# A change to a kernel

A Trainium2 kernel in raw Bass. Each change is traced through the code before it is run; then its result is given, and at the end why.

## The inputs

From the reference program:

~~~python
D_MODEL = 2048
BATCH = 1
SEQ = 256
DEPTH = 2
CHUNK = 64
EPS = 1e-6
N_BRANCH = 3
BRANCH_WIDTH = D_MODEL // 2
S5_WIDTH = BRANCH_WIDTH
S5_GROUP = 16
S5_GROUPS = S5_WIDTH // S5_GROUP
S5_STATE = 64
S5_BLOCK = 128
SSD_INNER = BRANCH_WIDTH
SSD_HEAD_DIM = 64
SSD_HEADS = SSD_INNER // SSD_HEAD_DIM
SSD_GROUPS = 2
SSD_STATE = 128
SSD_CONV = 4
SSD_CONV_DIM = SSD_INNER + 2 * SSD_GROUPS * SSD_STATE
ATT_HEAD_DIM = 64
ATT_HEADS = BRANCH_WIDTH // ATT_HEAD_DIM
ATT_KV_HEADS = 4
ATT_REP = ATT_HEADS // ATT_KV_HEADS
ATT_WIDTH = ATT_HEADS * ATT_HEAD_DIM
ATT_KV_WIDTH = ATT_KV_HEADS * ATT_HEAD_DIM
WINDOW = 128
WINDOW_CHUNKS = WINDOW // CHUNK
ROT_DIM = ATT_HEAD_DIM // 4
ROPE_THETA = 500000.0
IN_SIZES = (S5_WIDTH, S5_WIDTH, SSD_INNER, SSD_CONV_DIM, SSD_HEADS,
            ATT_WIDTH, ATT_KV_WIDTH, ATT_KV_WIDTH, ATT_WIDTH, N_BRANCH * D_MODEL)
D_IN = sum(IN_SIZES)
kernel_name = "hybrid_s5_ssd_swa_gated_trunk"
~~~

The reference program's inputs, by name, type and shape:

~~~text
x: float32 [1, 256, 2048]
norm_w: float32 [2, 2048]
w_in: float32 [2, 2048, 13328]
s5_a_re: float32 [2, 64, 64]
s5_a_im: float32 [2, 64, 64]
s5_b_re: float32 [2, 64, 64, 16]
s5_b_im: float32 [2, 64, 64, 16]
s5_c_re: float32 [2, 64, 16, 64]
s5_c_im: float32 [2, 64, 16, 64]
s5_d: float32 [2, 1024]
s5_log_dt: float32 [2, 64]
s5_w_glu: float32 [2, 1024, 1024]
s5_b_glu: float32 [2, 1024]
ssd_conv_w: float32 [2, 4, 1536]
ssd_conv_b: float32 [2, 1536]
ssd_dt_bias: float32 [2, 16]
ssd_a_log: float32 [2, 16]
ssd_d: float32 [2, 16]
ssd_norm_w: float32 [2, 1024]
att_q_norm: float32 [2, 64]
att_k_norm: float32 [2, 64]
att_sinks: float32 [2, 16]
w_branch: float32 [2, 3, 1024, 2048]
w_out: float32 [2, 2048, 2048]
~~~

## The kernel

This version passes the check below. Parts that the changes do not touch are left out, as marked.

~~~python
import math
from contextlib import ExitStack
import numpy as np
import concourse.bass as bass
from concourse import mybir
F32 = mybir.dt.float32
F32R = mybir.dt.float32r
ALU = mybir.AluOpType
ACT = mybir.ActivationFunctionType
AX = mybir.AxisListType
P = 128
D_MODEL, TOK, DEPTH = 2048, 256, 2
KT = D_MODEL // P
# ... lines 14 to 20 left out
PAIR = 2048
RAW, SPLIT = 2, 2
N_BC, N_KV, N_U, N_IN, N_GATE = 0, 4, 8, 16, 48
N_SG, N_GLU, N_BR, N_OUT, N_LAYER = 96, 104, 108, 132, 148
# ... lines 25 to 49 left out
def constants():
# ... lines 51 to 60 left out
    rot = np.zeros((P, P))
# ... lines 62 to 91 left out
    def mark(self, ins, name):
        self.seen.append(name)
        ins.then_inc(self.sem, 1)
        return ins
# ... lines 96 to 100 left out
def program(nc, x, norm_w, params, consts, bdense, stream, xs_out, order):
    with ExitStack() as ctx:
        def sem(name):
            return ctx.enter_context(nc.semaphore(name))
# ... lines 105 to 115 left out
        raw = sb("raw", [P, RAW, PAIR])
# ... lines 117 to 150 left out
        xc = sb("xc", [P, TOK])
        tt = sb("tt", [P, TOK])
        xdt = sb("xdt", [P, 2, 2, 64])
        m1 = sb("m1", [P, 3, P])
        ex = sb("ex", [P, 384])
        stt_ = sb("stt", [P, 384])
        sc = sb("sc", [P, 384])
        pr = sb("pr", [P, 384])
        pt = sb("pt", [P, 384])
        qn = sb("qn", [P, TOK])
        qh = sb("qh", [P, TOK])
        rq = sb("rq", [P, TOK])
        rv = sb("rv", [P, TOK])
# ... lines 164 to 170 left out
        small = sb("small", [P, 16])
        gt = sb("gt", [P, 4, TOK])
# ... lines 173 to 197 left out
        gin = al("gin", [P, 2, 2, TOK])
# ... lines 199 to 203 left out
        by = ctx.enter_context(nc.psum_tensor("by", [P, 512], F32))
        b4 = ctx.enter_context(nc.psum_tensor("b4", [P, 512], F32))
        b5 = ctx.enter_context(nc.psum_tensor("b5", [P, 512], F32))
        b6 = ctx.enter_context(nc.psum_tensor("b6", [P, 512], F32))
        b7 = ctx.enter_context(nc.psum_tensor("b7", [P, 512], F32))
        ps_s5 = bs[:, 0:256]
        ps_ssd = by[:, 0:256]
        ps_att = by[:, 256:512]
        gscr = nc.dram_tensor("gscr", [3 * KT, P, TOK], F32)
        kscr = nc.dram_tensor("kscr", [2, P, TOK], F32)
        landed = [sem(f"landed{i}") for i in range(RAW)]
        hi_done = sem("hi_done")
        lo_done = sem("lo_done")
        pair_done = sem("pair_done")
        spilled = [sem(f"spilled{i}") for i in range(4)]
# ... lines 219 to 227 left out
        gate_in = [sem(f"gate_in{i}") for i in range(2)]
# ... lines 229 to 242 left out
                s = Steps(sem({"P": "pe", "V": "vec", "A": "act", "G": "pool"}[e] + {"L": "_layer", "M": "_mix", "S": "_s5"}[kind]),
                          None if order is None else order[kind + e])
                steps[kind + e] = s
        LP, LV, LA, LG = (steps["L" + e] for e in "PVAG")
        MP, MV, MA, MG = (steps["M" + e] for e in "PVAG")
        SP, SV, SA, SGp = (steps["S" + e] for e in "PVAG")
        def C(name, w=None):
            a, n = CC[name]
            return cst[:, a:a + (w or n)]
# ... lines 252 to 254 left out
        class Where:
            def __init__(self, e):
                self.e, self.b = e, {}
            def layer(self, L):
                for s in (LP, LV, LA, LG):
                    self.b[s] = self.e.snap((L + 2) * s.n)
            def tile(self, L, I, c):
                for s in (MP, MV, MA, MG):
                    self.b[s] = self.e.snap((L * 8 + I * 2 + (c + 2)) * s.n)
            def s5(self, L, I, more):
                for s in (SP, SV, SA, SGp):
                    self.b[s] = self.e.snap((L * 8 + I + (more + 2)) * s.n)
            def last_tile(self, L):
                for s in (MP, MV, MA, MG, SP, SV, SA, SGp):
                    self.b[s] = self.e.snap((L * 8 + 9) * s.n)
            def wait(self, s, name, back=0):
                self.e.wait_ge(s.sem, self.b[s] + (s.place(name) - back * s.n))
            def settle(self):
                self.e.sem_inc(passed, 1)
        block = ctx.enter_context(nc.Block())
        @block.sync
        def _(e):
            for q in range(4):
                e.dma_start(proj[:, 4 * q:4 * q + 4, :], x[:, 4 * q:4 * q + 4, :]).then_inc(x_in[q], 16)
                if q == 0:
                    e.dma_start(nw[:, 0:DEPTH, :], norm_w).then_inc(nw_in, 16)
            for j in range(RAW):
# ... lines 282 to 295 stand in the diff
        def _(e):
            W = Where(e)
            for s in (LG, MG, SGp):
                e.sem_inc(s.sem, 2 * s.n)
            e.sem_inc(x_out, 64)
            e.sem_inc(x_sum, 1)
            def sum_squares(first, tile, known):
                e.wait_ge(x_sq, first)
                e.wait_ge(x_sum, first)
                W.settle()
                e.tensor_tensor(ssum[:], ssum[:], tile, ALU.add).then_inc(x_sum, 1)
            e.memset(nw[:, DEPTH, :], 1.0).then_inc(nw_pad, 1)
# ... lines 308 to 313 left out
            def s5_tile(L, I, more, between):
# ... lines 315 to 320 left out
                def turns(j):
# ... lines 322 to 326 left out
                    if j == 2 and more:
                        W.wait(MG, "end")
                    W.settle()
                    SGp.mark(e.tensor_scalar(tA[:], C("iota"), cur5[:, j:1 + j], ROUND, ALU.mult, ALU.add), f"ta{j}")
                    SGp.mark(e.tensor_scalar(tB[:], C("iota"), cur5[:, 4 + j:5 + j], 0.0, ALU.mult, ALU.add), f"tb{j}")
                    W.wait(SGp, f"ta{j}")
                    W.settle()
# ... lines 334 to 337 left out
                    W.settle()
                    SGp.mark(e.tensor_scalar(tA[:], C("iota"), cur5[:, 8 + j:9 + j], 0.0, ALU.mult, ALU.add), f"te{j}")
# ... lines 340 to 342 left out
                    W.settle()
# ... lines 344 to 347 left out
                W.settle()
# ... lines 349 to 352 left out
                for r in range(2):
                    SGp.mark(e.tensor_tensor(bz[:, r], bd[:, r * 64:r * 64 + 64].unsqueeze(1).broadcast_to([P, 8, 64]),
                                             C("bmask").unsqueeze(2).broadcast_to([P, 8, 64]), ALU.mult), f"bz{r}")
# ... lines 356 to 367 left out
            with e.Fori(0, DEPTH) as L:
                W.layer(L)
                lw = e.snap(L * N_LAYER + RAW + 2)
                e.wait_ge(lo_done, lw)
# ... lines 372 to 385 left out
                with e.Fori(0, 4) as I:
                    def mixer_tile(c):
# ... lines 388 to 391 left out
                        W.wait(MA, "end", 2)
                        W.wait(MG, "end", 1)
                        cc = cur[:, c, :]
# ... lines 395 to 399 left out
                        W.wait(MG, "cur4a")
                        W.settle()
                        MG.mark(e.tensor_scalar(cc[:, 27:28], cc[:, 27:28], 0.5, 0.0, ALU.mult, ALU.add), "cur4")
                        if c == 0:
                            W.wait(MP, "A3_1", 1)
# ... lines 405 to 412 left out
                        W.wait(MG, "vcur")
# ... lines 414 to 417 left out
                e.wait_ge(pair_done, e.snap(L * N_LAYER + N_OUT + SPLIT))
# ... lines 419 to 434 left out
        def _(e):
# ... lines 436 to 441 left out
            def hi(nb, j):
                if isinstance(nb, int):
                    e.wait_ge(landed[j % RAW], 16 * (j // RAW + 1))
                    e.wait_ge(pair_done, nb + (j + 1))
                else:
                    e.wait_ge(landed[j % RAW], nb[1] + 16 * (j // RAW))
                    e.wait_ge(pair_done, nb[0] + (j + 1))
                e.activation(w_hi[:, j % SPLIT, :], raw[:, j % RAW, :], ACT.Copy).then_inc(hi_done, 1)
# ... lines 450 to 453 left out
            def inv_sqrt(S_, name, out, logs, v, wait):
                wait()
                S_.mark(e.activation(logs, v, ACT.Ln), name + "_ln")
                W.wait(S_, name + "_ln")
                S_.mark(e.activation(out, logs, ACT.Exp, scale=-0.5), name + "_r")
# ... lines 459 to 465 left out
            with e.Fori(0, DEPTH) as L:
                W.layer(L)
                e.wait_ge(pair_done, e.snap(L * N_LAYER + SPLIT))
# ... lines 469 to 471 left out
                inv_sqrt(LA, "rs", rstd[:], sv[:, 1, :], sv[:, 0, :], lambda: W.wait(LV, "rs_v"))
                nb = start(L, 0)
                for n in range(16):
                    hi(nb, n + 2)
                    if n == 0:
                        e.wait_ge(par_in, e.snap((L + 1) * 16))
                        LA.mark(e.activation(sp[:, 0, :], PR("log_dt", 0, ST), ACT.Exp), "s5_dt")
                        LA.mark(e.activation(sd[:, 6, 0:16], PR("a_log", 0, 16), ACT.Exp), "exp_a")
                        LA.mark(e.activation(wdt_hi[:], PR("w_dt", 0, KT * 16).rearrange("p (k c) -> p k c", k=KT), ACT.Copy), "wdt_hi")
                        LA.mark(e.activation(bgh[:], PR("b_glu", 0, BT), ACT.Copy, scale=0.5), "bgh")
                        W.wait(LV, "s5_ax")
                        LA.mark(e.activation(sp[:, 2, :], sp[:, 1, :], ACT.Tanh, scale=0.5), "s5_tanh")
                    if n == 1:
                        W.wait(LV, "turn_abs")
                        LA.mark(e.activation(sp[:, 5, :], sp[:, 3, :], ACT.Sin, scale=TWO_PI / 2), "s5_sin")
                        LA.mark(e.activation(sp[:, 6, :], sp[:, 4, :], ACT.Sin, scale=-TWO_PI / 2, bias=C("half_pi")), "s5_cos")
                    if n == 5:
                        W.wait(LV, "dt_abs")
                        LA.mark(e.activation(sd[:, 2, :], sd[:, 1, :], ACT.Exp, scale=-1.0), "dt_exp")
# ... lines 491 to 493 left out
                    if 4 <= n < 8:
# ... lines 495 to 498 left out
                        LA.mark(e.activation(bt[:], kk[:, 2, 0:TOK] if t % 2 == 0 else kk[:, 2, TOK:], ACT.Tanh, scale=0.5), f"bc_tanh{t}")
                    if n == 8:
                        inv_sqrt(LA, "k", kk[:, 0, :], kk[:, 1, :], kk[:, 3, :], lambda: W.wait(LV, "k_v"))
                    if n == 13:
                        W.wait(LV, "k_fin")
                        e.dma_start(kscr.rearrange("a p t -> p a t"), kt[:]).then_inc(k_out, 16)
                        LA.mark(e.activation(small[:, 12:13], C("half_pi"), ACT.Copy), "prep_end")
                def sines(j):
                    W.wait(SGp, f"frac{j}")
                    W.wait(SV, f"q2_{j + 2}" if j < 2 else f"q2_{j - 2}", 1 if j < 2 else 0)
                    SA.mark(e.activation(tab[:, j % 2, 1, :], frac[:, j % 2, :], ACT.Sin, scale=TWO_PI), f"sin{j}")
                    W.wait(SA, f"cos{j - 1}" if j else "cos3", 0 if j else 1)
                    SA.mark(e.activation(zabs[:], frac[:, j % 2, :], ACT.Abs), f"abs{j}")
                    W.wait(SA, f"abs{j}")
                    SA.mark(e.activation(tab[:, j % 2, 0, :], zabs[:], ACT.Sin, scale=-TWO_PI, bias=C("half_pi")), f"cos{j}")
# ... lines 514 to 516 left out
                def gelu_tanh():
                    W.wait(SV, "g5b")
                    SA.mark(e.activation(t5[:], t5[:], ACT.Tanh, scale=GELU), "g5t")
                with e.Fori(0, 4) as I:
                    nb = start(L, N_IN, I, 8)
                    W.s5(L, I, 0)
                    for s in range(8):
                        hi(nb, s + 2)
                        if s == 0:
                            sines(0)
                            sines(1)
                        if s == 2:
                            sines(2)
                        if s == 4:
                            sines(3)
                        if s == 7:
                            gelu_square()
# ... lines 534 to 590 stand in the diff
                            if t == 3:
                                att_exp(0)
# ... lines 593 to 611 stand in the diff
                                W.settle()
                                MA.mark(e.activation(ys[:, bass.ds(i + AG, 1), :], proj[:, bass.ds(i + Q, 1), :], ACT.Copy), "end")
                W.last_tile(L)
                W.wait(SV, "s5g2")
                W.wait(MV, "end")
                W.wait(MP, "A3_1")
                W.wait(SGp, "end")
                for s in range(4):
                    e.wait_ge(spilled[s], e.snap((L * 12 + 13) * 16))
                nb = start(L, N_SG)
                def sg_tanh(j):
# ... lines 623 to 625 left out
                    LA.mark(e.activation(tsg[:, j % 2], proj[:, SG + 2 * j:SG + 2 * j + 2, :], ACT.Tanh, scale=0.5), f"sg_t{j}")
                def glu_hi(j):
                    W.wait(LV, f"glu_y{j}")
                    LA.mark(e.activation(ys[:, SG + 2 * j:SG + 2 * j + 2, :], proj[:, 2 * j:2 * j + 2, :], ACT.Copy), f"glu_hi{j}")
                for n in range(12):
                    hi(nb, n + 2)
                    if n == 0:
                        LA.mark(e.activation(g2_hi[:], proj[:, 0:BT, :], ACT.Copy), "g2_hi")
# ... lines 634 to 639 left out
                    if n == 5:
                        inv_sqrt(LA, "ssd", acc[:, 0, :], nrm[:, 1, :], nrm[:, 0, :], lambda: W.wait(LV, "ssd_v"))
                    if n in (6, 7):
                        for q in range(2 * n - 12, 2 * n - 10):
                            W.wait(LV, f"ssd_w{q}")
                            LA.mark(e.activation(ys[:, XS + 2 * q:XS + 2 * q + 2, :], proj[:, Z + 2 * q:Z + 2 * q + 2, :], ACT.Copy), f"ssd_hi{q}")
                    if n == 7:
                        sg_tanh(0)
                    if n >= 8:
# ... lines 649 to 652 left out
                        for a in range(2):
                            m = 2 * j + a
                            LA.mark(e.activation(tg[:, j % 2, a, :], mm[:, n % 2, a * 256:a * 256 + 256], ACT.Tanh, scale=0.25,
                                                 bias=bgh[:, m:m + 1]), f"glu_t{m}")
                        if j < 3:
                            sg_tanh(j + 1)
                        if j:
                            glu_hi(j - 1)
                glu_hi(3)
                W.wait(LV, "glu_lo3")
# ... lines 663 to 671 stand in the diff
                            if u % 3 == 2:
                                m = u // 3
                                e.wait_ge(merged, e.snap((L * 16 + I * 8 + (m + 1))))
                                W.settle()
                                e.activation(h_hi[:, bass.ds(I * 8 + m, 1), :], acc[:, m % 2, :], ACT.Copy).then_inc(merged_hi, 1)
                with e.Fori(0, 4) as I:
                    nb = start(L, N_OUT, I, 4)
                    for j in range(4):
                        hi(nb, j + 2)
                        e.wait_ge(x_new, e.snap(L * 16 + I * 4 + (j + 1)))
                        W.settle()
# ... lines 683 to 685 left out
        def _(e):
            W = Where(e)
            for s in (LV, MV, SV):
                e.sem_inc(s.sem, 2 * s.n)
            e.sem_inc(lo_done, RAW)
            e.sem_inc(summed, 5)
            def lo(nb, j):
                e.wait_ge(hi_done, nb + (j + 1))
                e.tensor_tensor(w_lo[:, j % SPLIT, :], raw[:, j % RAW, :], w_hi[:, j % SPLIT, :].bitcast(F32),
                                ALU.subtract).then_inc(lo_done, 1)
# ... lines 696 to 699 left out
            def newton(S, nm, y, t, v):
                W.wait(S_A[S], nm + "_r")
                S.mark(tt_(t, y, y, ALU.mult), nm + "_n1")
                W.wait(S, nm + "_n1")
                S.mark(tt_(t, t, v, ALU.mult), nm + "_n2")
                W.wait(S, nm + "_n2")
                S.mark(e.tensor_scalar(t, t, -0.5, 1.5, ALU.mult, ALU.add), nm + "_n3")
                W.wait(S, nm + "_n3")
                S.mark(tt_(y, y, t, ALU.mult), nm + "_n4")
                W.wait(S, nm + "_n4")
            S_A = {LV: LA, MV: MA}
# ... lines 711 to 715 left out
            lo(0, 0)
            lo(0, 1)
            e.wait_ge(const_in, 16)
            with e.Fori(0, DEPTH) as L:
# ... lines 720 to 810 left out
                def conv(dst, src, wcol, S_, nm):
                    S_.mark(e.tensor_scalar(dst, src, wcol(3), wcol(4), ALU.mult, ALU.add), nm + "0")
                    for sft in range(1, 4):
                        W.wait(S_, nm + f"{sft - 1}")
# ... lines 815 to 896 left out
                def s5_halves(I, more):
                    bu = b4[:].rearrange("p (a b) -> p a b", a=2)
                    p2 = prod2[:]
                    def back(j):
# ... lines 901 to 903 left out
                        W.wait(SP, f"C{j - 2}" if j >= 2 else f"C{j + 2}", 0 if j >= 2 else 1)
# ... lines 905 to 931 left out
                    def out():
                        W.wait(SP, "C3")
                        SV.mark(e.scalar_tensor_tensor(y5[:], u, cur5[:, 16:17], ps_s5, ALU.mult, ALU.add), "y5")
# ... lines 935 to 989 left out
                e.wait_ge(lo_done, e.snap(L * N_LAYER + N_GATE + 2 + RAW))
                W.settle()
                with e.Fori(0, 4) as I:
                    nb = e.snap(L * N_LAYER + N_GATE + I * 12)
# ... lines 994 to 996 left out
                    for c in range(2):
                        W.tile(L, I, c)
                        i = I * 2 + c
                        cc = cur[:, c, :]
                        def slot(k):
                            return flat(proj[:, bass.ds(i + k, 1), :])
                        def st_make(h):
                            W.wait(MA, f"ex{h}")
                            W.wait(MP, "ys0" if h else "ys1", 0 if h else 1)
                            MV.mark(tt_(stt_[:], ex[:], flat(gm[:, bass.ds(I // 2, 1), :]), ALU.mult), f"ST{h}")
                        def att_scores(h):
                            W.wait(MP, f"A1_{h}")
                            W.wait(MA, "pes0" if h else "pes1", 0 if h else 1)
                            MV.mark(e.scalar_tensor_tensor(sc[:], b7[:, 0:384], HD ** -0.5, C("amask"), ALU.mult, ALU.add), f"sc{h}")
                            W.wait(MV, f"sc{h}")
                            W.wait(MV, f"den{h ^ 1}", 0 if h else 1)
                            MV.mark(e.tensor_reduce(small[:, 0:1], sc[:, 0:128], AX.X, ALU.max), f"mx0{h}")
                            MV.mark(e.tensor_reduce(small[:, 1:2], sc[:, 128:384], AX.X, ALU.max), f"mx1{h}")
                            W.wait(MV, f"mx1{h}")
                            MV.mark(e.tensor_scalar(small[:, 2:4], small[:, 0:2], cc[:, 24 + h:25 + h], -1.0, ALU.max, ALU.mult), f"nm{h}")
                        def att_sum(h):
                            W.wait(MA, f"pes{h}")
                            MV.mark(tt_(small[:, 6:8], small[:, 6:8], small[:, 4:6], ALU.add), f"den{h}")
                            W.wait(MV, f"den{h}")
                            W.wait(MA, "pn10" if h else "pn11", 0 if h else 1)
                            MV.mark(e.reciprocal(small[:, 10:12], small[:, 6:8]), f"rden{h}")
                        for t in range(6):
                            s = 6 * c + t
                            e.wait_ge(pair_done, nb + (s + 3))
                            e.wait_ge(spilled[s % 4], sb0 + 16 * (s // 4))
                            MV.mark(tt_(gt[:, s % 4, :], mm[:, s % 2, 0:256], rstd[:], ALU.mult), f"gt{t}")
                            if t == 0:
# ... lines 1029 to 1042 stand in the diff
                                W.wait(MP, "xT")
                                W.wait(MP, "ys1", 1)
                                W.wait(MG, "cur1")
# ... lines 1046 to 1107 stand in the diff
                            if t == 5:
                                W.wait(MP, "A3_1")
                                MV.mark(e.scalar_tensor_tensor(slot(Q), ps_att, 0.5, ta[:], ALU.mult, ALU.mult), "yatt")
                                W.wait(MA, "end")
                                MV.mark(tt_(flat(ys[:, bass.ds(i + Q, 1), :]), slot(Q),
                                            flat(ys[:, bass.ds(i + AG, 1), :]).bitcast(F32), ALU.subtract), "end")
                W.last_tile(L)
                W.wait(MP, "A3_1")
                W.wait(SGp, "end")
                W.wait(MG, "end")
                nb = e.snap(L * N_LAYER + N_SG)
# ... lines 1119 to 1122 left out
                for n in range(12):
# ... lines 1124 to 1128 left out
                    lo(nb, n + 2)
# ... lines 1130 to 1132 left out
                    if n == 5:
                        for s in range(4):
                            e.wait_ge(spilled[s], e.snap((L * 12 + 13) * 16))
                            W.settle()
# ... lines 1137 to 1161 left out
                W.settle()
                with e.Fori(0, 2) as I:
                    nb = e.snap(L * N_LAYER + N_BR + I * 12)
# ... lines 1165 to 1167 left out
                    for j in range(12):
                        e.wait_ge(pair_done, nb + (j + 3))
                        e.wait_ge(gate_in[j % 2], gb + 16 * (j // 2))
# ... lines 1171 to 1211 left out
        def _(e):
# ... lines 1213 to 1220 left out
            def pair(nb, j, before=None):
                e.wait_ge(lo_done, nb + (j + 1 + RAW))
# ... lines 1223 to 1229 left out
            def units(nb, j, sides, before=None):
                e.wait_ge(lo_done, nb + (j + 1 + RAW))
# ... lines 1232 to 1241 left out
            with e.Fori(0, DEPTH) as L:
# ... lines 1243 to 1250 left out
                for n in range(16):
                    if n in (6, 7):
                        e.wait_ge(lo_done, nb + (n + 1 + RAW))
# ... lines 1254 to 1332 left out
                W.settle()
                with e.Fori(0, 4) as I:
                    nb = e.snap(L * N_LAYER + N_GATE + I * 12)
                    W.s5(L, I, 4)
                    bu, cs = s5_products(I, 4)
                    for c in range(2):
                        W.tile(L, I, c)
                        i = I * 2 + c
                        def diff(h):
                            W.wait(MA, f"m1_{h}2")
                            W.wait(MA, f"ex{h ^ 1}", 0 if h else 1)
                            if not h:
                                W.wait(MV, "xdt")
                            e.matmul(b6[:, 0:256], m1[:, 0, :], C("tri"), start=True, stop=False)
                            e.matmul(b6[:, 128:256], m1[:, 1, :], C("tri", P), start=False, stop=True)
                            MP.mark(e.matmul(b6[:, 256:384], m1[:, 2, :], C("tri", P), start=True, stop=True), f"diff{h}")
                        def ssd_y(h):
# ... lines 1350 to 1353 left out
                            e.matmul(ps_ssd[rows, :], xdt[:, 0, h, :], stt_[:, 0:256], start=True, stop=False)
                            MP.mark(e.matmul(ps_ssd[rows, 128:256], xdt[:, 1, h, :], stt_[:, 256:384], start=False, stop=True), f"ys{h}")
                        def a1(h):
                            W.wait(MV, f"sc{h ^ 1}", 0 if h else 1)
                            if not h:
                                W.wait(MV, "qh")
                                W.wait(MG, "vcur")
# ... lines 1361 to 1363 left out
                            e.matmul(b7[:, 0:128], qh[rows, 0:P], kcur[rows, 0:P], start=True, stop=True)
                            MP.mark(e.matmul(b7[:, 128:384], qh[rows, P:TOK], kcur[rows, :], start=True, stop=True), f"A1_{h}")
                        def a2(h):
                            W.wait(MA, f"pn1{h}")
                            W.wait(MA, f"pt{h ^ 1}", 0 if h else 1)
                            for q in range(3):
                                ins = e.transpose(b5[:, q * P:q * P + P], pr[:, q * P:q * P + P], C("ident"))
                            MP.mark(ins, f"A2_{h}")
                        def a3(h):
                            W.wait(MA, f"pt{h}")
                            W.wait(MV, "yv")
                            rows = slice(64 * h, 64 * h + 64)
                            e.matmul(ps_att[rows, :], vcur[:, 0, :], pt[:, 0:256], start=True, stop=False)
                            MP.mark(e.matmul(ps_att[rows, 128:256], vcur[:, 1, :], pt[:, 256:384], start=False, stop=True), f"A3_{h}")
                        def halfway(t):
                            def stage(q):
                                if q == 2 and t == 1:
                                    W.wait(MA, "q_sq")
                                    W.wait(MV, "q_s", 1)
                                    W.wait(MV, "sc1", 1)
# ... lines 1384 to 1390 stand in the diff
                            s = 6 * c + t
                            pair(nb, s, halfway(t))
                            if t == 1:
                                W.wait(MV, "xc")
                                W.wait(MA, "ex1", 1)
                                for a in range(2):
                                    ins = e.transpose(b6[:, a * P:a * P + P], xc[:, a * P:a * P + P], C("ident"))
# ... lines 1398 to 1405 stand in the diff
                                diff(1)
                            if t == 4:
                                a2(0)
                                ssd_y(1)
                            if s == 0:
# ... lines 1411 to 1427 stand in the diff
                                a3(1)
                W.last_tile(L)
                nb = e.snap(L * N_LAYER + N_SG)
                for n in range(12):
                    if n < 8:
                        pair(nb, n)
                    else:
                        if n == 8:
                            W.wait(LV, "g2_lo")
                        units(nb, n, [(g2_hi, g2_lo)] * 2)
                    if 2 <= n < 6:
                        q = n - 2
                        W.wait(LA, f"ssd_sq{q}")
                        for a in range(2):
                            ins = e.matmul(b4[:, 0:256], C("ones"), ssq[:, q % 2, a * 256:a * 256 + 256],
# ... lines 1443 to 1448 left out
                W.settle()
                with e.Fori(0, 2) as I:
                    nb = e.snap(L * N_LAYER + N_BR + I * 12)
# ... lines 1452 to 1454 left out
                W.settle()
                with e.Fori(0, 4) as I:
                    nb = e.snap(L * N_LAYER + N_OUT + I * 4)
# ... lines 1458 to 1467 left out
INPUTS = ("x", "norm_w", "params", "consts", "bdense", "stream")
def lay_out(i):
    f = np.float32
    def tiles(a, n):
        return a.reshape(DEPTH, n, P).transpose(0, 2, 1)
    def states(a):
        return a.reshape(DEPTH, ST, 2, S5_STATE).transpose(0, 2, 3, 1).reshape(DEPTH, P, ST)
    def rows(a):
        return np.broadcast_to(a[:, None, :], (DEPTH, P, a.shape[1]))
    w_in = i["w_in"].reshape(DEPTH, KT, P, -1)
# ... lines 1478 to 1483 left out
    par = {
        "a_re": states(i["s5_a_re"]), "a_im": states(i["s5_a_im"]),
        "log_dt": states(np.broadcast_to(i["s5_log_dt"][:, :, None], (DEPTH, S5_GROUPS, S5_STATE))),
        "s5_d": tiles(i["s5_d"], BT), "b_glu": tiles(i["s5_b_glu"], BT),
        "conv": np.concatenate([i["ssd_conv_w"], i["ssd_conv_b"][:, None]], 1).reshape(DEPTH, 5, 12, P).transpose(0, 3, 2, 1)
        .reshape(DEPTH, P, 60),
        "ssd_norm": tiles(i["ssd_norm_w"], BT),
        "ssd_d": tiles(np.repeat(i["ssd_d"], HD, axis=1), BT),
        "q_norm": np.tile(i["att_q_norm"], (1, 2))[:, :, None], "k_norm": np.tile(i["att_k_norm"], (1, 2))[:, :, None],
        "dt_bias": rows(i["ssd_dt_bias"]), "a_log": rows(i["ssd_a_log"]), "sinks": rows(i["att_sinks"]),
        "w_dt": w_in[:, :, :, at["dt"]:at["dt"] + 16].transpose(0, 2, 1, 3).reshape(DEPTH, P, KT * 16),
        "c_re": i["s5_c_re"].reshape(DEPTH, ST, 2, 16, 64).transpose(0, 2, 4, 1, 3).reshape(DEPTH, P, ST * 16),
        "c_im": i["s5_c_im"].reshape(DEPTH, ST, 2, 16, 64).transpose(0, 2, 4, 1, 3).reshape(DEPTH, P, ST * 16),
    }
    params = np.empty((DEPTH, P, NPP), f)
    for n, (a, w) in PP.items():
        params[:, :, a:a + w] = par[n]
    b = np.stack([i["s5_b_re"], i["s5_b_im"]], 3)
    bdense = b.reshape(DEPTH, BT, 8, S5_STATE, 2, S5_GROUP).transpose(0, 1, 2, 5, 4, 3).reshape(DEPTH, BT, P, 2 * S5_STATE)
    stream = np.empty((DEPTH, N_LAYER, P, PAIR), f)
    def full(n, w4, col):
        stream[:, n] = w4[:, :, :, col:col + P].transpose(0, 2, 1, 3).reshape(DEPTH, P, PAIR)
    def unit(n, a, w4, col):
        stream[:, n, :, a * 1024:a * 1024 + 1024] = w4[:, :, :, col:col + P].transpose(0, 2, 1, 3).reshape(DEPTH, P, 1024)
# ... lines 1508 to 1512 left out
    for at_pair, n in ((N_U, "u"), (N_SG, "sg"), (N_IN, "z"), (N_IN + 8, "xs"), (N_IN + 16, "q"), (N_IN + 24, "ag")):
        for m in range(BT):
            full(at_pair + m, w_in, at[n] + m * P)
    for m in range(KT):
        for k, br in enumerate(BRANCHES):
            full(N_GATE + 3 * m + k, w_in, at["gates"] + br * D_MODEL + m * P)
    glu = i["s5_w_glu"].reshape(DEPTH, BT, P, BW)
    for m in range(BT):
        unit(N_GLU + m // 2, m % 2, glu, m * P)
    for m in range(KT):
        for k, br in enumerate(BRANCHES):
            u = 3 * m + k
            unit(N_BR + u // 2, u % 2, i["w_branch"][:, br].reshape(DEPTH, BT, P, D_MODEL), m * P)
# ... lines 1526 to 1536 stand in the diff
    return args + [nc.dram_tensor("out_0", (DEPTH + 1, P, KT, TOK), F32, kind="ExternalOutput").ap()]
def kernel(**inputs):
    import concourse.bacc as _bacc
    from concourse.bass_utils import run_bass_kernel_spmd as _run
    arrays = lay_out({k: np.asarray(v) for k, v in inputs.items()})
    order = None
    for _ in range(2):
        nc = _bacc.Bacc("TRN2", target_bir_lowering=False, num_devices=1)
        order = program(nc, *declare(nc, arrays), order)
    r = _run(nc, [{f"in_{n}": arrays[n] for n in INPUTS}], core_ids=[0])
    y = r.results[0]["out_0"][DEPTH]
    return np.ascontiguousarray(y.transpose(1, 0, 2).reshape(D_MODEL, TOK).T)[None]
~~~

## The check

Each version is built for the chip and then run in the instruction-level simulator with its race detector on. The run must end, and the outputs must be finite and agree with the reference within bounds. A version can fail by a data race, a semaphore race, a deadlock, NaN or inf, wrong values, a read of memory that it has not written, or a refusal by the build. The simulator fills memory that was never written with NaN and refuses most reads of bytes that still belong to an earlier tile.

## Change 1, to the kernel above

~~~diff
--- before.py
+++ after.py
@@ -282,14 +282,41 @@
                 e.dma_start(raw[:, j, :], stream[j]).then_inc(landed[j], 16)
                 if j == 0:
                     e.dma_start(cst[:], consts).then_inc(const_in, 16)
-            with e.Fori(0, DEPTH * N_LAYER // RAW - 1) as I:
-                nb = e.snap(I * RAW)
-                for j in range(RAW):
-                    e.wait_ge(lo_done, nb + (j + 1 + RAW))
-                    e.dma_start(raw[:, j, :], stream[nb + (j + RAW)]).then_inc(landed[j], 16)
-            for j in range(2):
-                e.wait_ge(lo_done, DEPTH * N_LAYER + j + 1)
-                e.dma_start(raw[:, j, :], stream[j]).then_inc(landed[j], 16)
+            W = Where(e)
+            def load(nb, j):
+                e.wait_ge(lo_done, nb + (j + 1 + RAW))
+                e.dma_start(raw[:, j % RAW, :], stream[nb + (j + RAW)]).then_inc(landed[j % RAW], 16)
+            with e.Fori(0, DEPTH) as L:
+                with e.Fori(0, N_GATE // 2 + 1) as I:
+                    nb = e.snap(L * N_LAYER + I * 2)
+                    for j in range(2):
+                        load(nb, j)
+                with e.Fori(0, 4) as I:
+                    nb = e.snap(L * N_LAYER + N_GATE + I * 12)
+                    g0 = e.snap(I * 12)
+                    for c in range(2):
+                        W.b[MA] = e.snap((L * 8 + I * 2 + (c + 2)) * MA.n)
+                        for t in range(6):
+                            s = 6 * c + t
+                            W.wait(MA, f"gate{t}")
+                            e.dma_start(gscr[g0 + s], gt[:, s % 4, :]).then_inc(spilled[s % 4], 16)
+                            load(nb, s + 2)
+                with e.Fori(0, (N_BR - N_SG) // 2 - 1) as I:
+                    nb = e.snap(L * N_LAYER + (N_SG + 2) + I * 2)
+                    for j in range(2):
+                        load(nb, j)
+                for s in range(4):
+                    e.wait_ge(spilled[s], e.snap((L * 12 + 13) * 16))
+                W.settle()
+                with e.Fori(0, (N_OUT - N_BR) // 2) as I:
+                    nb = e.snap(L * N_LAYER + N_BR + I * 2)
+                    for j in range(2):
+                        load(nb, j)
+                        e.dma_start(gin[:, j % 2], gscr.rearrange("(n a) p t -> n p a t", a=2)[I * 2 + j]).then_inc(gate_in[j % 2], 16)
+                with e.Fori(0, (N_LAYER - N_OUT) // 2) as I:
+                    nb = e.snap(L * N_LAYER + N_OUT + I * 2)
+                    for j in range(2):
+                        load(nb, j)
             e.wait_ge(x_out, (DEPTH + 1) * 64)
             e.wait_ge(x_copied, 16)
         @block.gpsimd
@@ -534,57 +561,55 @@
                             gelu_tanh()
                 with e.Fori(0, 4) as I:
                     nb = start(L, N_GATE, I, 12)
-                    g0 = e.snap(I * 12)
                     W.s5(L, I, 4)
                     for c in range(2):
                         W.tile(L, I, c)
                         i = I * 2 + c
                         cc = cur[:, c, :]
+                        def sum_decays(h):
+                            W.wait(MG, "cur1")
+                            W.wait(MP, "diff0" if h else "diff1", 0 if h else 1)
+                            for q, (nm, b) in enumerate((("strict", 0), ("ones", 1), ("strict", 1))):
+                                MA.mark(e.activation(m1[:, q, :], C(nm), ACT.Copy, scale=cc[:, 16 + 2 * b + h:17 + 2 * b + h]),
+                                        f"m1_{h}{q}")
+                        def head_exp(h):
+                            W.wait(MP, f"diff{h}")
+                            W.wait(MV, "ST1" if h == 0 else "ST0", 1 if h == 0 else 0)
+                            MA.mark(e.activation(ex[:], b6[:, 0:384], ACT.Exp), f"ex{h}")
+                        def att_exp(h):
+                            W.wait(MV, f"nm{h}")
+                            W.wait(MA, f"pn1{h ^ 1}", 0 if h else 1)
+                            W.wait(MP, f"A2_{h ^ 1}", 0 if h else 1)
+                            MA.mark(e.activation(pr[:, 0:128], sc[:, 0:128], ACT.Exp, bias=small[:, 2:3],
+                                                 accum_out=small[:, 4:5]), f"pe0{h}")
+                            MA.mark(e.activation(pr[:, 128:384], sc[:, 128:384], ACT.Exp, bias=small[:, 3:4],
+                                                 accum_out=small[:, 5:6]), f"pe1{h}")
+                            MA.mark(e.activation(small[:, 6:8], small[:, 2:4], ACT.Exp, bias=cc[:, 24 + h:25 + h]), f"pes{h}")
+                        def att_norm(h):
+                            W.wait(MV, f"rden{h}")
+                            MA.mark(e.activation(pr[:, 0:128], pr[:, 0:128], ACT.Copy, scale=small[:, 10:11]), f"pn0{h}")
+                            MA.mark(e.activation(pr[:, 128:384], pr[:, 128:384], ACT.Copy, scale=small[:, 11:12]), f"pn1{h}")
+                        def pt_out(h):
+                            W.wait(MP, f"A2_{h}")
+                            W.wait(MP, "A3_0" if h else "A3_1", 0 if h else 1)
+                            MA.mark(e.activation(pt[:], b5[:, 0:384], ACT.Copy), f"pt{h}")
                         for t in range(6):
                             s = 6 * c + t
+                            if t == 5:
+                                pt_out(1)
                             hi(nb, s + 2)
-                            if s == 0:
-                                sines(0)
-                                sines(1)
+                            if t == 1:
+                                inv_sqrt(MA, "q", qh[:], rq[:], rv[:], lambda: W.wait(MV, "q_v"))
                             W.wait(MV, f"gt{t}")
                             MA.mark(e.activation(gt[:, s % 4, :], gt[:, s % 4, :], ACT.Tanh, scale=0.5), f"gate{t}")
-                            W.wait(MA, f"gate{t}")
-                            e.dma_start(gscr[g0 + s], gt[:, s % 4, :]).then_inc(spilled[s % 4], 16)
-                            def sum_decays(h):
-                                W.wait(MG, "cur1")
-                                W.wait(MP, "diff0" if h else "diff1", 0 if h else 1)
-                                for q, (nm, b) in enumerate((("strict", 0), ("ones", 1), ("strict", 1))):
-                                    MA.mark(e.activation(m1[:, q, :], C(nm), ACT.Copy, scale=cc[:, 16 + 2 * b + h:17 + 2 * b + h]),
-                                            f"m1_{h}{q}")
-                            def head_exp(h):
-                                W.wait(MP, f"diff{h}")
-                                W.wait(MV, "ST1" if h == 0 else "ST0", 1 if h == 0 else 0)
-                                MA.mark(e.activation(ex[:], b6[:, 0:384], ACT.Exp), f"ex{h}")
-                            def att_exp(h):
-                                W.wait(MV, f"nm{h}")
-                                W.wait(MA, f"pn1{h ^ 1}", 0 if h else 1)
-                                W.wait(MP, f"A2_{h ^ 1}", 0 if h else 1)
-                                MA.mark(e.activation(pr[:, 0:128], sc[:, 0:128], ACT.Exp, bias=small[:, 2:3],
-                                                     accum_out=small[:, 4:5]), f"pe0{h}")
-                                MA.mark(e.activation(pr[:, 128:384], sc[:, 128:384], ACT.Exp, bias=small[:, 3:4],
-                                                     accum_out=small[:, 5:6]), f"pe1{h}")
-                                MA.mark(e.activation(small[:, 6:8], small[:, 2:4], ACT.Exp, bias=cc[:, 24 + h:25 + h]), f"pes{h}")
-                            def att_norm(h):
-                                W.wait(MV, f"rden{h}")
-                                MA.mark(e.activation(pr[:, 0:128], pr[:, 0:128], ACT.Copy, scale=small[:, 10:11]), f"pn0{h}")
-                                MA.mark(e.activation(pr[:, 128:384], pr[:, 128:384], ACT.Copy, scale=small[:, 11:12]), f"pn1{h}")
-                            def pt_out(h):
-                                W.wait(MP, f"A2_{h}")
-                                W.wait(MP, "A3_0" if h else "A3_1", 0 if h else 1)
-                                MA.mark(e.activation(pt[:], b5[:, 0:384], ACT.Copy), f"pt{h}")
                             if t == 0:
                                 W.wait(MP, "q_ss", 1)
                                 MA.mark(e.activation(tq[:], proj[:, bass.ds(i + Q, 1), :], ACT.Square), "q_sq")
                                 W.wait(MV, "conv3")
                                 MA.mark(e.activation(tt[:], xc[:], ACT.Tanh, scale=0.5), "xc_tanh")
                                 sum_decays(0)
-                            if t == 1:
-                                inv_sqrt(MA, "q", qh[:], rq[:], rv[:], lambda: W.wait(MV, "q_v"))
+                                sines(2 * c)
+                                sines(2 * c + 1)
                             if t == 2:
                                 head_exp(0)
                                 sum_decays(1)
@@ -593,19 +618,13 @@
                                 head_exp(1)
                                 att_norm(0)
                             if t == 4:
+                                att_exp(1)
                                 pt_out(0)
-                                att_exp(1)
+                                att_norm(1)
                                 MA.mark(e.activation(tz[:], proj[:, bass.ds(i + Z, 1), :], ACT.Tanh, scale=0.5), "tz")
                                 MA.mark(e.activation(ta[:], proj[:, bass.ds(i + AG, 1), :], ACT.Tanh, scale=0.5), "ta")
-                                att_norm(1)
-                            if t == 5:
-                                pt_out(1)
-                            if s == 5:
-                                sines(2)
-                                sines(3)
-                            if s == 10:
+                            if s == 11:
                                 gelu_square()
-                            if s == 11:
                                 gelu_tanh()
                             if t == 5:
                                 W.wait(MV, "yatt")
@@ -663,9 +682,6 @@
                 with e.Fori(0, 2) as I:
                     nb = start(L, N_BR, I, 12)
                     for j in range(12):
-                        e.wait_ge(lo_done, nb[0] + (j + 1 + RAW))
-                        W.settle()
-                        e.dma_start(gin[:, j % 2], gscr.rearrange("(n a) p t -> n p a t", a=2)[I * 12 + j]).then_inc(gate_in[j % 2], 16)
                         hi(nb, j + 2)
                         for a in range(2):
                             u = 2 * j + a
@@ -1029,14 +1045,6 @@
                                 W.wait(MG, "cur5")
                                 W.wait(MP, "xT", 1)
                                 conv(xc[:], slot(XS), lambda k: cc[:, k:1 + k], MV, "conv")
-                            if t == 3:
-                                att_scores(0)
-                            if t == 4:
-                                att_scores(1)
-                            lo(nb, s + 2)
-                            if t == 0:
-                                W.wait(MA, "xc_tanh")
-                                MV.mark(e.scalar_tensor_tensor(xc[:], tt[:], 1.0, xc[:], ALU.add, ALU.mult), "xc")
                             if t == 1:
                                 W.wait(MP, "q_ss")
                                 MV.mark(e.tensor_scalar(rv[:], b7[:, 0:256], 1.0 / HD, EPS, ALU.mult, ALU.add), "q_v")
@@ -1046,62 +1054,73 @@
                                 MV.mark(tt_(xdt[:], b6[:, 0:256].rearrange("p (a h d) -> p a h d", a=2, h=2),
                                             cc[:, 20:24].rearrange("p (a h) -> p a h", a=2).unsqueeze(3).broadcast_to([P, 2, 2, 64]),
                                             ALU.mult), "xdt")
+                            if t == 2:
                                 newton(MV, "q", qh[:], rq[:], rv[:])
                                 W.wait(MP, "q_rot", 1)
                                 MV.mark(e.scalar_tensor_tensor(qn[:], slot(Q), PR("q_norm"), qh[:], ALU.mult, ALU.mult), "qn")
+                            if t == 3:
+                                att_scores(0)
+                            if t == 4:
+                                att_scores(1)
+                            if s == 11:
+                                out()
+                            lo(nb, s + 2)
+                            if t == 0:
+                                W.wait(MA, "xc_tanh")
+                                MV.mark(e.scalar_tensor_tensor(xc[:], tt[:], 1.0, xc[:], ALU.add, ALU.mult), "xc")
                             if t == 2:
                                 W.wait(MV, "qn")
                                 MV.mark(tt_(qh[:], qn[:], C("cos"), ALU.mult), "q_c")
+                                st_make(0)
                                 W.wait(MP, "q_rot")
                                 MV.mark(tt_(rq[:], b7[:, 256:512], C("sin"), ALU.mult), "q_s")
                                 W.wait(MV, "q_s")
                                 MV.mark(tt_(qh[:], qh[:], rq[:], ALU.add), "qh")
-                                st_make(0)
                             if t == 3:
                                 att_sum(0)
                                 st_make(1)
                             if t == 4:
                                 att_sum(1)
+                                W.wait(MP, "ys1")
+                                W.wait(MG, "cur4")
+                                MV.mark(e.scalar_tensor_tensor(xc[:], xc[:], cc[:, 27:28], ps_ssd, ALU.mult, ALU.add), "yv")
+                            if t == 5:
                                 W.wait(MA, "tz")
                                 MV.mark(e.scalar_tensor_tensor(tz[:], tz[:], 1.0, slot(Z), ALU.add, ALU.mult), "zb")
                                 W.wait(MA, "ta")
                                 MV.mark(e.scalar_tensor_tensor(ta[:], ta[:], 1.0, slot(AG), ALU.add, ALU.mult), "ab")
-                                W.wait(MP, "ys1")
-                                W.wait(MG, "cur4")
-                                MV.mark(e.scalar_tensor_tensor(xc[:], xc[:], cc[:, 27:28], ps_ssd, ALU.mult, ALU.add), "yv")
-                                W.wait(MV, "yv")
+                                W.wait(MV, "zb")
                                 MV.mark(e.scalar_tensor_tensor(slot(Z), xc[:], 0.5, tz[:], ALU.mult, ALU.mult), "yz")
-                            if s == 0:
+                            if s == 1:
                                 back(0)
                                 inputs(0)
-                            if s == 1:
+                            if s == 2:
                                 scan(0)
-                            if s == 2:
+                            if s == 3:
                                 forth(0)
                                 states(0)
-                            if s == 3:
+                            if s == 4:
                                 back(1)
+                            if s == 5:
                                 inputs(1)
-                            if s == 5:
                                 scan(1)
+                            if s == 6:
                                 forth(1)
                                 states(1)
-                            if s == 6:
+                            if s == 7:
                                 back(2)
                                 inputs(2)
-                            if s == 7:
+                            if s == 8:
                                 scan(2)
                                 forth(2)
+                            if s == 9:
                                 states(2)
-                            if s == 8:
                                 back(3)
+                            if s == 10:
                                 inputs(3)
-                            if s == 9:
                                 scan(3)
                                 forth(3)
                                 states(3)
-                            if s == 10:
-                                out()
                             if s == 11:
                                 gelu_inner()
                                 gelu()
@@ -1384,7 +1403,10 @@
                                     MP.mark(e.matmul(b7[:, 0:256], C("blk"), tq[:], start=True, stop=True), "q_ss")
                                 if q == 2 and t == 4:
                                     a1(1)
-                                if q == 2 and t == 5:
+                                if q == 2 and t == 3:
+                                    W.wait(MV, "qn")
+                                    MP.mark(e.matmul(b7[:, 256:512], C("rot"), qn[:], start=True, stop=True), "q_rot")
+                                if q == 3 and t == 5:
                                     a2(1)
                             return stage
                         for t in range(6):
@@ -1398,8 +1420,6 @@
                                 MP.mark(ins, "xT")
                             if t == 2:
                                 diff(0)
-                                W.wait(MV, "qn")
-                                MP.mark(e.matmul(b7[:, 256:512], C("rot"), qn[:], start=True, stop=True), "q_rot")
                             if t == 3:
                                 a1(0)
                                 ssd_y(0)
@@ -1411,17 +1431,17 @@
                                 bu(0)
                             if s == 2:
                                 bu(1)
-                            if s == 3:
+                            if s == 4:
                                 cs(0)
-                            if s == 4:
+                            if s == 5:
                                 bu(2)
-                            if s == 6:
+                            if s == 7:
                                 cs(1)
-                            if s == 7:
+                            if s == 8:
                                 bu(3)
-                            if s == 9:
+                            if s == 10:
                                 cs(2)
-                            if s == 10:
+                            if s == 11:
                                 cs(3)
                             if t == 5:
                                 a3(0)
@@ -1526,11 +1546,12 @@
     w_out = i["w_out"].reshape(DEPTH, KT, P, D_MODEL)
     for m in range(KT):
         full(N_OUT + m, w_out, m * P)
+    stream = stream.reshape(DEPTH * N_LAYER, P, PAIR)
     return {
         "x": np.ascontiguousarray(i["x"][0].T.reshape(KT, P, TOK).transpose(1, 0, 2)),
         "norm_w": np.ascontiguousarray(i["norm_w"].reshape(DEPTH, KT, P).transpose(2, 0, 1)),
         "params": params, "consts": constants(), "bdense": np.ascontiguousarray(bdense),
-        "stream": stream.reshape(DEPTH * N_LAYER, P, PAIR),
+        "stream": np.concatenate([stream, stream[:RAW]]),
     }
 def declare(nc, arrays):
     args = [nc.dram_tensor(f"in_{n}", arrays[n].shape, F32, kind="ExternalInput").ap() for n in INPUTS]
~~~

### Trace

1. The diff, hunk by hunk.
   - Sync: one flat load loop becomes per-layer loops. It now also issues the `gscr` spills and the `gin` loads. It touches `raw`, `landed`, `lo_done`, `spilled`, `gate_in` and MA.
   - Scalar gate loop: helpers are hoisted and the spill is removed. `pt_out(1)` goes ahead of `hi` at t=5, the `inv_sqrt` for q goes ahead of the gate, `sines` move to t=0, `att_exp(1)` goes ahead of `pt_out(0)`, and `gelu_square` moves to s=11.
   - Scalar branch loop: the `gin` DMA and its `lo_done` wait are removed.
   - Vector gate loop: q_v, `xdt`, the q `newton`, qn and `out()` now come before `lo`. `st_make(0)` is earlier, the zb/ab/yz work moves to t=5, and the S5 steps shift later.
   - Tensor: `q_rot` moves into t=3 at stage 2, `a2(1)` to stage 3, and the S5 products shift.
   - Host: `stream` gains RAW rows.

2. Does the new load sequence cover every chunk once? Per layer the first loop makes 25 trips of two, loading rows 2..51. The gate loop calls `load(nb, s + 2)`, so its row is 48+12I+s+4, giving 52..99. Then 5 trips load 100..109, 12 trips load 110..133 and 8 trips load 134..149. Layer 1 loads 150..297. `np.concatenate([stream, stream[:RAW]])` gives 298 rows, so row 297 is in bounds. Every `nb` is even, so `j % RAW` keeps its parity. Row n+2 waits for `lo_done` n+3, which is lo of chunk n with the initial 2 included.

3. Can the spill on the load queue block itself? At step s sync waits for gate{t}, spills, then waits for lo of chunk s+2. Scalar issues hi(s+2) before gate{t}, and its row was loaded at step s-2. Vector needs `spilled[s % 4]` only from step s-4. The `gscr` writes number 12 per semaphore per layer, matching `(L * 12 + 13) * 16` with one initial 16. This part has no cycle of its own.

4. Are the `gin` loads ordered after the spills? The four `spilled` waits precede them on the same queue, and `load(nb, j)` carries the old `lo_done` threshold. The old issue point was also behind scalar's `W.wait(LV, "glu_lo3")`. Now lo of chunk 108 (n=10 of the SG loop) suffices. What `gin` overlaps, through `al`, is in lines left out, so nothing is concluded.

5. Does moving `q_rot` to t=3 stall vector? At t=2 vector issues lo(s+2), q_c and `st_make(0)`, then waits for q_rot. Tensor reaches it inside pair(3), which needs lo of chunk 3, issued at t=1. `st_make(0)` needs ex0, hence diff0, which tensor issues at t=2 after m1_02 and xdt, both earlier. In b7, `q_rot` writes 256:512 and `a1(0)` later writes 128:384; `W.wait(MV, "qh")` puts the read q_s first. That closes.

6. Is the attention chain at t=4 sound? Tensor: A1_1 mid-pair, then `a2(0)`. Vector: sc1 and nm1 before lo. Scalar: `att_exp(1)` waits for nm1, pn10 and A2_0, all reachable, and `pes1` overwrites `small[:, 6:8]` only after nm1, which follows rden0 on vector. `a2(1)` at t=5 stage 3 waits for pn11 and pt0, both from scalar at t=4.

7. Mark order of the S5 sequences: scalar does sines 0,1,2,3 and then gelu. Tensor does bu0, bu1, cs0, bu2, cs1, bu3, cs2, cs3. Vector keeps back..states for 0..3 and then `out`. Each order is unchanged. `out()` at s=11 waits for C3, issued by tensor at s=11 after states(3) from vector's s=10. `cs(3)` precedes `a3`, so this is reachable.

8. What does scalar now need before hi at t=5? `if t == 5: pt_out(1)` precedes `hi(nb, s + 2)`. `pt_out(1)` waits for A2_1 and `W.wait(MP, "A3_0" ...)` of the same tile. A3_0 is marked by `a3(0)` in tensor's t=5 tail, after pair(5). Take c=0, s=5: scalar does not issue hi(7) until tensor has passed everything ahead of `a3(0)`.

9. What is ahead of `a3(0)` on tensor at s=5? The new line `if s == 5: bu(2)` stands above `if t == 5: a3(0)`. What does `bu(2)` need? Vector's view is `bu = b4[:].rearrange("p (a b) -> p a b", a=2)`. `bz[:, r]` has 8 groups of 64 states for r = real and imaginary, so each of four state tiles is 128 columns per r. Its products are two [128, 256] outputs, 512 fp32 columns, all of the one 2 KiB bank `b4`. The Trainium skill's PSUM page puts 512 fp32 values in a bank. So `bu(2)` overwrites what `bu(1)` left, and must follow vector's `inputs(1)`. The body of `bu` is left out, but the passing schedule fits: inputs(1) at s=3, bu(2) at s=4.

10. Where is `inputs(1)` now? Vector has `if s == 5: inputs(1); scan(1)`, after `lo(nb, s + 2)`. That `lo(nb, 7)` waits for `hi_done` of chunk 7, which is scalar's hi(7).

11. Closing the loop at s=5, c=0, I=0:
   - vector, in lo(7), waits for scalar's hi(7);
   - scalar, in `pt_out(1)` before hi(7), waits for A3_0;
   - tensor, in `bu(2)` before `a3(0)`, waits for vector's inputs(1);
   - vector's inputs(1) stands behind lo(7).

   Can any party go round? Each engine's stream is in program order and these are blocking waits. chunk 7's lo cannot come from an earlier step: s=4 issues lo(6). The old code issued hi(7) before `pt_out(1)` and inputs(1) two steps earlier, so neither edge existed.

12. Do the other S5 steps share this? At s=11 `cs(3)` needs states(3) from s=10, before lo(13), so it passes. `bu(1)` at s=2 follows inputs(0) at s=1, and `bu(3)` at s=8 follows inputs(2) at s=7. Only `bu(2)` and inputs(1) fall in the same t=5 step.

13. Weighing: the cycle at s=5 is met in the first gate group, on every schedule, given that `bu(2)` waits for `b4` to be read. Were there no such wait, tensor would overwrite `b4` before inputs(1) reads it, which would also fail. The `gin` overlap is undecided and later. The expected first failure is a hang among vector, scalar and tensor.

Verdict before the run: it deadlocks (chance of passing: 10 in 100).

### Result

The version passed the check.

## Why change 1 passed

A near version deadlocked:

~~~text
DeadlockException: Deadlock detected!
simulate(): machine quiescent with 6 timeline(s) still parked — deadlock:
  Core 0: ACT waits for SP, SP waits for ACT.
  The program has branches, so an instruction said to be still to come may never run.
  Core 0: ACT is stuck at I-9277 (FusedRegOps, just before kernel.py:475): landed0 (Sem100) is 400 and must be >= 416. SP I-157 (DMACopy, kernel.py:288) adds 16 on each pass of its loop, and SP is stuck in that loop at I-9171; 9 more instructions would add to it.
[cut]
~~~

From that version to this one:

~~~diff
--- before.py
+++ after.py
@@ -288,5 +288,5 @@
                 e.dma_start(raw[:, j % RAW, :], stream[nb + (j + RAW)]).then_inc(landed[j % RAW], 16)
             with e.Fori(0, DEPTH) as L:
-                with e.Fori(0, N_GATE // 2) as I:
+                with e.Fori(0, N_GATE // 2 + 1) as I:
                     nb = e.snap(L * N_LAYER + I * 2)
                     for j in range(2):
@@ -301,11 +301,12 @@
                             W.wait(MA, f"gate{t}")
                             e.dma_start(gscr[g0 + s], gt[:, s % 4, :]).then_inc(spilled[s % 4], 16)
-                            load(nb, s)
-                with e.Fori(0, (N_BR - N_SG) // 2) as I:
-                    nb = e.snap(L * N_LAYER + N_SG + I * 2)
+                            load(nb, s + 2)
+                with e.Fori(0, (N_BR - N_SG) // 2 - 1) as I:
+                    nb = e.snap(L * N_LAYER + (N_SG + 2) + I * 2)
                     for j in range(2):
                         load(nb, j)
                 for s in range(4):
                     e.wait_ge(spilled[s], e.snap((L * 12 + 13) * 16))
+                W.settle()
                 with e.Fori(0, (N_OUT - N_BR) // 2) as I:
                     nb = e.snap(L * N_LAYER + N_BR + I * 2)
~~~

The likeliest break is the spill's move onto the weight-load queue. At step s sync blocks on `W.wait(MA, f"gate{t}")` before its load, while scalar issues `hi(nb, s + 2)` ahead of that gate. So chunk s+2 must already have been loaded.

The lead-in `N_GATE // 2 + 1` makes 25 trips and loads rows 2 to 51, so chunks 50 and 51 are queued before the first gate wait. Then `load(nb, s + 2)` fetches row 48+12I+s+4, which scalar needs only at step s+2.

The near version ran 24 trips, ending at row 49, and loaded row 48+12I+s+2 after gate s. Slot 0 then had rows 0, 2, ..., 48: 25 loads, or 400. Scalar's `hi(nb, 2)` needs row 50, the 26th, or 416. These are the message's two numbers. Likely SP stood at gate0, which scalar marks only after that `hi`; the message names only ACT and SP waiting on each other.

The deciding rule is in the code: a queue that blocks on a result must already have issued the loads which that result needs. The SG loop, one trip shorter and starting at `N_SG + 2`, keeps each row loaded once.

On a chip. No chip run of this version is shown, and a pass in the simulator leaves that open.

The trace in hindsight. Step 9 went wrong: "So `bu(2)` overwrites what `bu(1)` left, and must follow vector's `inputs(1)`." The bodies of `bu`, `back` and `inputs` are left out, and no printed line makes `inputs(1)` the last reader of `b4`. The name and the old order were taken as proof.

The printed code offered another reading. `s5_halves` sets up `bu` from `b4`, and `p2` from `prod2`, just before `back`, and the change puts `back(1)` at s=4 and `inputs(1)` at s=5. If `back` reads the bank, `bu(2)` at s=5 waits only for vector's step 4, which does not need `hi` of chunk 7. The pass rules out the cycle of step 11; that `back` is the reader is likely, not shown.

Step 13's fallback, that without such a wait `b4` would be overwritten too early, rests on the same assumption and falls with it. Steps 2 and 3 counted the loads correctly and closed the place where the near version failed.

To carry over. When a blocking wait moves onto a load queue, count whether the loads needed to reach the awaited mark were issued before it. Do not close a deadlock cycle with an edge that no printed wait supplies.
